# A change to a kernel

A Trainium2 kernel in raw Bass. Each change is traced through the code before it is run; then its result is given, and at the end why.

## The inputs

From the reference program:

~~~python
D_MODEL = 1024
BATCH = 1
SEQ = 256
DEPTH = 2
DEC_BATCH = 8
DEC_SEQ = 8
PAST_LEN = 2048
PAGE_SIZE = 128
POOL_GROUPS = 4
POOL_GROUP_DIM = 128
POOL_WIDTH = POOL_GROUPS * POOL_GROUP_DIM
POOL_WINDOWS = (2, 4, 8, 16)
POOL_BUF = max(POOL_WINDOWS) - 1
POOL_OUT_GROUP = D_MODEL // POOL_GROUPS
CONV_WIDTH = 512
CONV_KERNEL = 31
CONV_BUF = CONV_KERNEL - 1
DN_HEADS = 4
DN_DK = 128
DN_DV = 128
DN_QK = DN_HEADS * DN_DK
DN_V = DN_HEADS * DN_DV
QKV_WIDTH = 2 * DN_QK + DN_V
SHORT_KERNEL = 4
SHORT_BUF = SHORT_KERNEL - 1
CHUNK = 64
N_BRANCH = 3
POOL_OFF = 0
CONV_A_OFF = POOL_OFF + POOL_WIDTH
CONV_B_OFF = CONV_A_OFF + CONV_WIDTH
QKV_OFF = CONV_B_OFF + CONV_WIDTH
Z_OFF = QKV_OFF + QKV_WIDTH
DNA_OFF = Z_OFF + DN_V
DNB_OFF = DNA_OFF + DN_HEADS
GATE_OFF = DNB_OFF + DN_HEADS
IN_COLS = GATE_OFF + N_BRANCH * D_MODEL
D_FF = 2816
N_EXPERTS = 8
TOP_K = 2
D_FF_EXPERT = 1408
N_DENSE = (DEPTH + 1) // 2
N_MOE = DEPTH // 2
DEEPNORM_ALPHA = (2 * DEPTH) ** 0.25
~~~

The reference program's inputs, by name, type and shape:

~~~text
x_prompt: float32 [1, 256, 1024]
x_sample: float32 [8, 8, 1024]
state_pool: float32 [2, 8, 15, 512]
state_conv: float32 [2, 8, 30, 512]
state_qkv_conv: float32 [2, 8, 3, 1536]
state_delta: float32 [2, 8, 4, 128, 128]
w_in: float32 [2, 1024, 6664]
w_pool: float32 [2, 4, 128, 256]
pool_scale: float32 [2, 1024]
w_dw: float32 [2, 31, 512]
b_dw: float32 [2, 512]
conv_ln_g: float32 [2, 512]
conv_ln_b: float32 [2, 512]
w_conv_out: float32 [2, 512, 1024]
w_short: float32 [2, 4, 1536]
a_log: float32 [2, 4]
dt_bias: float32 [2, 4]
dn_norm_g: float32 [2, 128]
w_dn_out: float32 [2, 512, 1024]
w_out: float32 [2, 1024, 1024]
ln1_g: float32 [2, 1024]
ln1_b: float32 [2, 1024]
ffn_wg: float32 [1, 1024, 2816]
ffn_wu: float32 [1, 1024, 2816]
ffn_wd: float32 [1, 2816, 1024]
w_router: float32 [1, 1024, 8]
b_router: float32 [1, 8]
moe_wg: float32 [1, 8, 1024, 1408]
moe_wu: float32 [1, 8, 1024, 1408]
moe_wd: float32 [1, 8, 1408, 1024]
ln2_g: float32 [2, 1024]
ln2_b: float32 [2, 1024]
~~~

## The kernel

This version passes the check below. Parts that the changes do not touch are left out, as marked.

~~~python
import numpy as np
DEPTH, D, SEQ, NSEQ, TS = 2, 1024, 256, 8, 8
T = SEQ + NSEQ * TS
KT = D // 128
H = 4
CK, SK_, PB = 31, 4, 15
CB, SB = CK - 1, SK_ - 1
FT = 11
NE = 8
CAP = 128
ALPHA = (2 * DEPTH) ** 0.25
CHUNK = 64
# ... lines 13 to 30 left out
MG, MU, MD = 8, 8, FT
# ... lines 32 to 35 left out
PAR = {}
# ... lines 37 to 42 left out
CON = {}
# ... lines 44 to 51 left out
def build(nc, io):
# ... lines 53 to 56 left out
    ALU, ACT, AX = mybir.AluOpType, mybir.ActivationFunctionType, mybir.AxisListType
    ctx = ExitStack()
    with ctx:
        base = (nc.sbuf_base + 31) // 32 * 32
        def size(shape):
            return (int(np.prod(shape[1:])) * 4 + 31) // 32 * 32
        def lay(at, *plan):
            out = []
            for name, shape, dt in plan:
                assert base + at + size(shape) <= nc.sbuf_usable_end, (name, base + at + size(shape))
                out.append(nc.alloc_sbuf_tensor_at(name, shape, dt, offset=base + at))
                at += size(shape)
            return out + [at]
# ... lines 70 to 91 left out
        (qxp, qxs, qh, qT, kT, vT, Z, S, oT, tp, ts, TEMP) = lay(
            max(E1, E2), ("qxp", [128, 2, SB + SEQ], f32), ("qxs", [128, 2, NSEQ, SB + TS], f32),
            ("qh", [128, 12, NSEQ, SB], f32),
            ("qT", [128, H, T], f32), ("kT", [128, H, T], f32), ("vT", [128, H, T], f32), ("Z", [128, H, T], f32),
            ("S", [128, H, 128], f32), ("oT", [128, H, T], f32),
            ("tp", [128, 12, SB], f32), ("ts", [128, 12, NSEQ, SB], f32))
# ... lines 98 to 103 left out
        (vblk, _) = lay(E3 - size([1, 2, T]) - 4 * size([1, H, 128]), ("vblk", [64, NSEQ, 128], f32))
        (pw, _) = lay(max(E1, E2), ("pw", [128, 2, PB + SEQ], f32))
# ... lines 106 to 111 left out
        (gexp, _) = lay(HT, ("gexp", [128, NE, 128], f32))
# ... lines 113 to 115 left out
        (yh0, yl0, yh1, rk, rc, _) = lay(ACC + size([128, KT, T]), ("yh0", [128, D], f32r), ("yl0", [128, D], f32r),
                                         ("yh1", [128, D], f32r), ("rk", [128, 5, 3, NE], f32), ("rc", [128, 2, 3, NE, NE], f32))
        (yl1, _) = lay(SQAT, ("yl1", [128, D], f32r))
        assert size([1, D]) <= size([1, KT, NE]) + size([1, NE]) + size([1, 2, T]) + size([1, T])
        yh, yl = (yh0, yh1), (yl0, yl1)
        (sqx, _) = lay(sum(size(s) for s in ([1, NCON], [1, DEPTH, NPAR], [1, KT, T])), ("sqx", [128, KT, T], f32))
        XS = sum(size(s) for s in ([1, NCON], [1, DEPTH, NPAR], [1, KT, T]))
        (xeh, xel, xth, xtl, hTh, hTl, PT, Pm, E7) = lay(
            XS, ("xeh", [128, 2, KT, 2 * CAP], f32r), ("xel", [128, KT, 2 * CAP], f32r),
            ("xth", [128, 3, D], f32r), ("xtl", [128, 3, D], f32r),
            ("hTh", [128, FT, CAP], f32r), ("hTl", [128, FT, CAP], f32r),
# ... lines 127 to 132 stand in the diff
            return ctx.enter_context(nc.semaphore(name))
        def C(name, rows=128):
            o, w = CON[name]
            return con[0:rows, o:o + w]
        def ones(rows=128, n=128):
            return C("ones", rows).broadcast_to([rows, n])
        def picked(i):
            o, _ = CON["pick"]
# ... lines 141 to 143 left out
        def P(l, name, i=0):
            o, _ = PAR[name]
# ... lines 146 to 175 left out
        f_hhi, f_hlo, acc_init = sem("f_hhi"), sem("f_hlo"), sem("acc_init")
# ... lines 177 to 180 left out
        pos_done, flag_made, gate_made = sem("pos_done"), sem("flag_made"), sem("gate_made")
        xt_mm, xt_act, xt_dve = sem("xt_mm"), sem("xt_act"), sem("xt_dve")
        m_raw = [sem(f"m_raw{i}") for i in range(MRAW)]
# ... lines 184 to 189 stand in the diff
        m_yhi, m_ylo, m_sc, m_acc = sem("m_yhi"), sem("m_ylo"), sem("m_sc"), sem("m_acc")
        acc_ready = sem("acc_ready")
        block = ctx.enter_context(nc.Block())
        def rows(t):
            return 128 if t < 2 else 64
# ... lines 195 to 199 left out
        FIRST = [sum(len(groups_of(v)) for v in range(u)) for u in range(NU)]
# ... lines 201 to 203 left out
        def bank_free(eng, l, g):
            n = l * len(GROUPS) + g - 4
            if n >= 0:
                eng.wait_ge(*evicted(*divmod(n, len(GROUPS))))
# ... lines 208 to 260 left out
        def mwidth(i):
            return FUNIT if i < MG + MU else D
        def m_rest(n):
# ... lines 264 to 270 stand in the diff
        STEPS = []
        def whole(u):
# ... lines 273 to 329 left out
        def _(sp):
# ... lines 331 to 337 left out
            def load_experts(l):
                lo, hi = e_range(l)
                with sp.Fori(lo, hi) as e:
                    for i in range(FU):
                        sp.wait_ge(f_lo, e * FU + (i + 1))
                        k = KT if i < 2 * FT else FT
                        if l == 0:
                            o = i * UNIT if i < 2 * FT else 2 * FT * UNIT + (i - 2 * FT) * FUNIT
                            src = io["w_ffn"][bass.ds(e, 1), :, o:o + k * 128].rearrange("e p n -> p (e n)")
                            dst = fraw[:, i % 5, 0:k * 128]
                        else:
# ... lines 349 to 353 left out
                            src = w[:, o:o + k * n].rearrange("p (k n) -> p k n", n=n)[:, :, 128 * c:128 * c + 128]
                            dst = fraw[:, i % 5, 0:k * 128].rearrange("p (k n) -> p k n", n=128)
                        sp.dma_start(dst, src).then_inc(fraw_in[i % 5], 16)
            sp.dma_start(X[:, 0:4, :], io["x"][:, 0:4, :]).then_inc(xa_in, 16)
            for l in range(DEPTH):
                load_block(l, 0)
                if l == 0:
                    sp.dma_start(X[:, 4:8, :], io["x"][:, 4:8, :]).then_inc(xb_in, 16)
# ... lines 362 to 366 left out
                if l == 0:
                    for dst, src in ((con[:, :], io["con"]), (wrt[:, :, :], io["w_router"]), (brt[:, :], io["b_router"])):
                        sp.dma_start(dst, src).then_inc(con_in, 16)
                for dst, src in ((wab[:, :, :], io["w_ab"][l]), (cxs[:, :, :, :], io["st_conv"][l]),
                                 (pxs[:, :, :, :], io["st_pool"][l])):
                    sp.dma_start(dst, src).then_inc(state_in, 16)
                for b in range(2, NB):
                    load_block(l, b)
                    if b == (U_G + 20) // 2:
# ... lines 376 to 378 left out
                        for dst, src in ((io["o_conv_p"][l], cxp[:, :, SEQ:]), (io["o_conv_s"][l], cxs[:, :, :, :]),
                                         (io["o_pool_p"][l], pxp[:, :, SEQ:]), (io["o_pool_s"][l], pxs[:, :, :, :]),
                                         (io["o_qkv_p"][l], tp[:, :, :]), (io["o_qkv_s"][l], ts[:, :, :, :])):
                            sp.dma_start(dst, src).then_inc(out_done, 16)
# ... lines 383 to 408 left out
            for m in range(0, KT, 2):
                sp.wait_ge(aff_done, shifts(DEPTH, 1) - KT + m + 2)
                sp.dma_start(io["y"][:, m:m + 2, :], X[:, m:m + 2, :]).then_inc(out_done, 16)
            sp.wait_ge(out_done, (NOUT * DEPTH + KT // 2) * 16)
        @block.gpsimd
        def _(pool):
            def expert_rests(l):
                with pool.Fori(*e_range(l)) as e:
                    for i in range(FU):
                        w = UNIT if i < 2 * FT else FUNIT
                        pool.wait_ge(f_hi, e * FU + (i + 1))
                        pool.tensor_tensor(fl[:, i % 3, 0:w], fraw[:, i % 5, 0:w],
                                           fh[:, i % 3, 0:w].bitcast(f32), ALU.subtract).then_inc(f_lo, 1)
# ... lines 422 to 429 left out
            def tap(l, i, k):
                if k == 0:
                    return
                n = tap_at(l, i, k)
                pool.wait_ge(tap_made, n)
# ... lines 435 to 441 stand in the diff
                    r = rows(t)
                    pool.tensor_tensor(xs[0:r, t, :], xtl[0:r, t, :].bitcast(f32), xth[0:r, t, :].bitcast(f32),
                                       ALU.add).then_inc(tok_sum, 1)
                pool.dma_start(x_tok[0:1, :], xg[64:65, 2, :]).then_inc(tok_out, 16)
                for t in range(3):
                    pool.wait_ge(tok_sum, t + 1)
# ... lines 448 to 461 stand in the diff
                    pool.wait_ge(split_lo, x_split(l))
                for z in (cxp[:, :, 0:CB], pxp[:, :, 0:PB], qxp[:, :, 0:SB], ab[:, :, :]):
                    pool.memset(z, 0.0).then_inc(hist_zero, 1)
                for kind, x in STEPS:
                    if kind == "ptap":
                        tap(l, *x)
                    elif kind == "unit" and x > U_WO:
# ... lines 469 to 472 left out
                        pool.tensor_tensor(rstd[:, :], X[:, 0, :] if m == 1 else rstd[:, :], X[:, m, :], ALU.add)\
                            .then_inc(xsum, 1)
                if l == 0:
                    expert_rests(l)
# ... lines 477 to 484 stand in the diff
                        sums(f_dev, 8 + 8 * (1 + NE), fsum, 0)
                pool.sem_inc(acc_summed, 1)
        @block.scalar
        def _(act):
            steps = [0]
            def link(ins):
                steps[0] += 1
                ins.then_inc(ach, 1)
                act.wait_ge(ach, steps[0])
            def head(n):
# ... lines 495 to 501 left out
                act.activation(Wh[:, n % 3, :], raw[:, b % 3, u % 2, :], ACT.Copy).then_inc(w_hi, 1)
            def unit(l, u):
# ... lines 504 to 506 left out
                bank = gbank(l, FIRST[u])
                pr, sa = bank[:, 0:SEQ], bank[:, SEQ:T].rearrange("p (b t) -> p b t", b=NSEQ)
                if u < U_AB:
# ... lines 510 to 520 left out
                    act.activation(ts[:, u, :, :], sa[:, :, TS - SB:TS], ACT.Copy).then_inc(tails_done, 1)
                    act.activation(qxp[:, u % 2, SB:], pr, ACT.Copy)
                    act.activation(qxs[:, u % 2, :, SB:], sa, ACT.Copy).then_inc(evict_act, 1)
                elif u < U_POOL:
                    i = (u - U_AB) // 2
                    if (u - U_AB) % 2 == 0:
                        act.activation(cxp[:, i, CB:], pr, ACT.Copy, scale=0.5)
                        act.activation(cxs[:, i, :, CB:], sa, ACT.Copy, scale=0.5).then_inc(evict_act, 1)
                    else:
                        if i:
                            act.wait_ge(glu_done, l * 4 + i)
                        act.activation(std[:, :], bank[:, 0:T], ACT.Tanh, scale=0.5).then_inc(evict_act, 1)
                elif u < U_Z:
                    act.activation(pxp[:, u - U_POOL, PB:], pr, ACT.Copy)
                    act.activation(pxs[:, u - U_POOL, :, PB:], sa, ACT.Copy).then_inc(evict_act, 1)
                elif u < U_G:
# ... lines 537 to 540 left out
                    act.activation(sq[:, i % 2, :], bank[:, 0:T], ACT.Tanh, scale=0.5).then_inc(evict_act, 1)
                else:
                    act.activation(G[:, u - U_G, :], bank[:, 0:T], ACT.Tanh, scale=0.5).then_inc(evict_act, 1)
# ... lines 544 to 557 left out
            def tap(l, i, k):
# ... lines 559 to 564 left out
                dst = cacc[:, i, :] if k == 0 else G[:, 20 + n % 4, :]
# ... lines 566 to 576 left out
            def qact(l, i):
                dst = (qT, kT, vT)[i // 4][:, i % 4, :]
# ... lines 579 to 581 left out
                act.activation(yb[:, i % 2, :], dst, ACT.Tanh, scale=0.5).then_inc(qt_done, 1)
                if i < 8:
# ... lines 584 to 586 left out
                    act.activation(sq[:, i % 2, :], dst, ACT.Square).then_inc(sqr_done, 1)
# ... lines 588 to 590 left out
            def ab_part(l, stage):
                if stage == 0:
                    act.wait_ge(ab_made, l + 1)
                    act.activation(std[0:8, :], PS[6][0:8, 0:T], ACT.Copy).then_inc(ab_moved, 1)
# ... lines 595 to 605 left out
            def ln(l, w):
                k, n0 = 8, ln_at(l, w)
                src = (None, X, acc)[w]
# ... lines 609 to 612 left out
                for m in range(k):
                    act.wait_ge(ln_cent, n0 + m + 1)
                    act.activation(sqx[:, m, :], src[:, m, :], ACT.Square).then_inc(ln_sq, 1)
# ... lines 616 to 618 left out
                if (l, w) == (DEPTH - 1, 2):
                    for m in range(k):
                        act.wait_ge(ln_norm, n0 + m + 1)
                        act.activation(X[:, m, :], X[:, m, :], ACT.Identity, bias=P(l, "ln2_b", m)).then_inc(aff_done, 1)
# ... lines 623 to 649 left out
            def dsplit(l):
                act.wait_ge(unit_done, l * NU + U_YP)
                for i in range(4):
                    act.wait_ge(d_made, l * 8 + 2 * i + 2)
                    act.activation(Xh[:, 4 + i, :], dif[:, i, :], ACT.Copy).then_inc(split_hi, 1)
            def csplit(l):
                for m in range(4):
                    act.wait_ge(csilu, l * 4 + m + 1)
                    act.activation(Xh[:, m, :], cacc[:, m, :], ACT.Copy, scale=0.5).then_inc(split_hi, 1)
            def delta(l, t, name):
# ... lines 660 to 687 left out
                elif name == "NT":
                    act.activation(NT[0:r, :, 0:r], b4[0:r], ACT.Copy).then_inc(inc, 1)
                elif name == "u":
                    if t < 2:
                        act.activation(uu[:, :, :], b4, ACT.Copy).then_inc(inc, 1)
                    else:
                        act.activation(uu[:, :, 0:r], b4, ACT.Copy).then_inc(inc, 1)
                elif name == "w":
                    act.activation(wT[:, :, 0:r], b4, ACT.Copy).then_inc(inc, 1)
                elif name == "v":
                    act.activation(vn[0:r, :, :], b[0:r, :].rearrange("p (h n) -> p h n", h=H), ACT.Copy).then_inc(inc, 1)
# ... lines 699 to 710 left out
            def rms(l, h):
                act.wait_ge(o_made, l * 4 + h + 1)
                act.activation(Xh[:, 4 + h, :], oT[:, h, :], ACT.Copy).then_inc(split_hi, 1)
            def mix(l, m):
                act.wait_ge(mix_done, l * 8 + m + 1)
                act.activation(Mh[:, m, :], G[:, m, :], ACT.Copy).then_inc(split_hi, 1)
            def fhead(e, i):
# ... lines 718 to 720 left out
                act.activation(fh[:, i % 3, 0:w], fraw[:, i % 5, 0:w], ACT.Copy).then_inc(f_hi, 1)
            def ffn(l):
                lo, hi = e_range(l)
                def hhead(e, j):
# ... lines 725 to 728 left out
                    act.activation(Hh[:, j, :], hf[:, j % 2, :], ACT.Copy).then_inc(f_hhi, 1)
# ... lines 730 to 750 left out
            def router(l):
                act.wait_ge(rt_made, 1)
                act.activation(std[0:8, :], PS[6][0:8, 0:T], ACT.Copy).then_inc(rt_moved, 1)
            def gates_everywhere():
                for t in range(3):
                    for half in range(2):
                        act.wait_ge(gb_done, 2 * t + half + 1)
                        act.activation(gbc[:, 4 * half:4 * half + 4, cols(t)],
                                       PS[6 + half][:, :].rearrange("p (e n) -> p e n", e=4)[:, :, 0:rows(t)], ACT.Copy)\
                            .then_inc(gb_copied, 1)
            def mhead(n):
                w = mwidth(n % MN)
                act.wait_ge(*m_loaded(n))
                if n >= MS:
# ... lines 765 to 788 stand in the diff
                        act.wait_ge(m_sc, 8 * (e // 2))
                    for c in range(2):
                        act.activation(yh[e % 2][:, 512 * c:512 * c + 512], PS[6 + c][:, :], ACT.Copy, scale=gslot[:, e:e + 1])\
                            .then_inc(m_yhi, 1)
                for n in range(MT):
                    e, i = divmod(n, MN)
# ... lines 795 to 798 left out
                    if (i == 4 and e == 0) or (i == 7 and e % 2 == 0 and e < NE - 2):
                        p = 0 if i == 4 else e // 2 + 1
                        act.wait_ge(m_gs, p + 1)
                        act.activation(gslot[:, 2 * p:2 * p + 2], PS[3][:, 0:4:2], ACT.Copy).then_inc(m_gsc, 1)
                    if i == MG - 1:
                        act.wait_ge(m_done, e * MN + MG)
# ... lines 805 to 807 left out
                    if i == 4 and e % 2:
                        act.wait_ge(m_pt, e // 2 + 1)
                        for j in range(2):
                            act.activation(PT[:, j, :], PS[3 + j][:, 0:T], ACT.Copy).then_inc(m_ptc, 1)
                    if i == MG + MU - 1:
                        for c in range(3):
                            k = min(4, FT - 4 * c)
                            act.wait_ge(m_t, e * 3 + (c + 1))
# ... lines 816 to 824 stand in the diff
                    act.wait_ge(xa_in if m < 4 else xb_in, 16)
                act.activation(Xh[:, m, :], X[:, m, :], ACT.Copy).then_inc(split_hi, 1)
                if m % 4 == 3:
                    head(m // 4)
            for l in range(DEPTH):
# ... lines 830 to 858 left out
                else:
                    router(l)
                    experts()
                    with act.If(overflow(act)):
                        act.wait_ge(m_acc, 4 * NE)
                        for m in range(KT):
                            act.activation(Xh[:, m, :], X[:, m, :], ACT.Copy).then_inc(split_hi, 1)
# ... lines 866 to 869 left out
        def _(pe):
# ... lines 871 to 937 left out
            def ln(l, w):
# ... lines 939 to 945 left out
                pe.matmul(PS[6][:, 0:T], ones(), rstd[:, :], start=True, stop=True).then_inc(ln_sum, 1)
# ... lines 947 to 950 left out
            def delta(l, t, name):
# ... lines 952 to 993 left out
                elif name in ("kt", "vt"):
# ... lines 995 to 997 left out
                    src = kT if name == "kt" else vT
# ... lines 999 to 1073 left out
                else:
                    h, half = int(name[1]), int(name[2])
                    if half == 0:
                        pe.wait_ge(vblk_made, l * 4 + h + 1)
                    ins = pe.matmul(b[:, :], kd[0:64, h, :], vblk[:, 4 * half:4 * half + 4, :], start=True, stop=True)
                ins.then_inc(dmm, 1)
# ... lines 1080 to 1086 stand in the diff
                    if q == 1:
                        router_tokens()
# ... lines 1089 to 1091 left out
            def gates_everywhere():
                for t in range(3):
                    pe.wait_ge(gx_made, t + 2)
                    for e in range(NE):
                        if e % 4 == 0 and t:
                            pe.wait_ge(gb_copied, 2 * t + e // 4 - 1)
                        ins = pe.matmul(PS[6 + e // 4][:, 128 * (e % 4):128 * (e % 4) + rows(t)], gexp[0:rows(t), e, :],
                                        C("ident", rows(t))[:, 0:rows(t)], start=True, stop=True)
                        if e % 4 == 3:
                            ins.then_inc(gb_done, 1)
            def experts():
# ... lines 1103 to 1126 stand in the diff
                        pe.wait_ge(m_tlo, 3 * e)
                    pe.wait_ge(m_p, 2 * p + 2)
                    if p < 2:
# ... lines 1130 to 1135 stand in the diff
                            ins = pe.matmul(PS[3][:, 2 * j:2 * j + 2], Pm[0:rows(t), p % 2, t, j, :].bitcast(f32),
                                            gate[0:rows(t), t, i:NE + 1:NE - i], start=(t == 0), stop=(t == 2))
# ... lines 1138 to 1145 left out
                def scatter(pair, m):
                    if m == 0:
                        pe.wait_ge(m_ylo, 4 * pair + 4)
                        pe.wait_ge(m_ptc, 2 * pair + 2)
                    elif m > 1:
                        pe.wait_ge(m_acc, 8 * pair + m - 1)
# ... lines 1152 to 1167 left out
                def last_up(e, rows_, xs):
                    for k in rows_:
                        pe.wait_ge(*m_rest(e * MN + MG + k))
                    for c in range(3):
# ... lines 1172 to 1174 left out
                        for k in rows_:
                            n, (xh, xl) = e * MN + MG + k, xs(k)
                            pe.matmul(o, xl, mh[:, n % MS, s], start=False, stop=False)
                            pe.matmul(o, xh, ml[:, n % MS, s], start=False, stop=False)
                            ins = pe.matmul(o, xh, mh[:, n % MS, s], start=False, stop=(k == MU - 1))
                            if c == 2:
# ... lines 1181 to 1210 stand in the diff
                        if k == 2 and e == 0:
                            slots(0, 0)
# ... lines 1213 to 1215 left out
                            scatter(e // 2 - 1, k - SCAT)
                    for k in range(SCAT, MU - 2):
# ... lines 1218 to 1234 stand in the diff
                        if k % 4 == 0:
                            pe.wait_ge(m_tlo, e * 3 + (k // 4 + 1))
                        wide(e * MN + MG + MU + k, PS[6:8], D, hTh[:, k, :], hTl[:, k, :], k == 0, k == MD - 1)
# ... lines 1238 to 1289 left out
        def _(dve):
# ... lines 1291 to 1295 left out
            def link(ins):
                dve.wait_ge(vch, step(ins))
            def seqs(ap):
                return ap.rearrange("p (b t) -> p b t", b=NSEQ)
            def qconv(l, i):
                dst = (qT, kT, vT)[i // 4][:, i % 4, :]
# ... lines 1302 to 1304 left out
                for k in range(SK_):
                    w = P(l, "w_short", SK_ * i + k)
                    for part in (0, 1):
                        src = qxp[:, s, k:k + SEQ] if part == 0 else qxs[:, s, :, k:k + TS]
# ... lines 1309 to 1319 left out
            def qact(l, i):
                dst = (qT, kT, vT)[i // 4][:, i % 4, :]
# ... lines 1322 to 1350 left out
            def pool(l, i, part):
# ... lines 1352 to 1354 left out
                src = pxp[:, i, :] if part == 0 else pxs[:, i, :, :]
# ... lines 1356 to 1376 left out
            def tap(l, i, k):
                w = P(l, "w_dw", CK * i + k)
                for part in (0, 1):
                    src = cxp[:, i, k:k + SEQ] if part == 0 else cxs[:, i, :, k:k + TS]
# ... lines 1381 to 1392 left out
            def ln(l, w):
                k, n0 = 8, ln_at(l, w)
                src = (None, X, acc)[w]
# ... lines 1396 to 1437 left out
            def acc_start(l):
                dve.wait_ge(aff_done, shifts(l, 2))
                dve.tensor_scalar(acc[:, :, :], X[:, :, :], ALPHA, None, ALU.mult).then_inc(acc_init, 1)
# ... lines 1441 to 1464 left out
            def delta(l, t, name):
# ... lines 1466 to 1478 left out
                if name[0] == "n":
                    i = int(name[1])
                    dst = (qT if i < 4 else kT)[:, i % 4, :]
# ... lines 1482 to 1525 left out
                elif name == "A":
                    link(dve.tensor_tensor(decT[0:r, :, 0:r], decT[0:r, :, 0:r], over(C("cum_" + p, r), H), ALU.mult))
                    dve.wait_ge(*read(l, 0, "n3"))
                    dst = eg[:, :, :] if t < 2 else wT[:, :, 64:128]
# ... lines 1530 to 1534 left out
                    link(dve.tensor_tensor(XX[0:r, :, 0:r], XX[0:r, :, 0:r], over(C("ident", r)[:, 0:r], H), ALU.add))
                    dve.wait_ge(*read(l, t, "NT"))
                    link(dve.tensor_tensor(YY[0:r, :, 0:r], NT[0:r, :, 0:r], lev(0, "lev0t"), ALU.mult))
                    dve.tensor_tensor(YY[0:r, :, 0:r], YY[0:r, :, 0:r], over(C("ident", r)[:, 0:r], H), ALU.add)\
# ... lines 1539 to 1549 left out
                elif name in ("p0", "p1"):
                    q = slice(64 * int(name[1]), 64 * int(name[1]) + 64)
                    dve.wait_ge(*read(l, t, "u"))
                    dve.tensor_tensor(vn[q, :, :], uu[q, :, :], b4[q], ALU.subtract).then_inc(inc, 1)
# ... lines 1554 to 1560 left out
                elif name == "p":
# ... lines 1562 to 1565 left out
                    dve.tensor_tensor(at[0], at[0], both[:, :, :, 0, :], ALU.subtract).then_inc(inc, 1)
# ... lines 1567 to 1571 left out
                elif name[0] == "s":
                    h, half = int(name[1]), int(name[2])
# ... lines 1574 to 1589 left out
            def wrest(n):
# ... lines 1591 to 1595 left out
                dve.tensor_tensor(Wl[:, n % 3, :], raw[:, b % 3, u % 2, :],
                                  Wh[:, n % 3, :].bitcast(f32), ALU.subtract).then_inc(w_lo, 1)
# ... lines 1598 to 1621 left out
            def mix(l, m):
                dve.wait_ge(split_hi, split(l, "m", m))
                dve.tensor_tensor(Ml[:, m, :], G[:, m, :], Mh[:, m, :].bitcast(f32), ALU.subtract).then_inc(split_lo, 1)
# ... lines 1625 to 1636 left out
            def ffn(l):
                lo, hi = e_range(l)
                def rest(e, j):
                    dve.wait_ge(f_hhi, e * FT + (j + 1))
                    dve.tensor_tensor(Hl[:, j, :], hf[:, j % 2, :], Hh[:, j, :].bitcast(f32), ALU.subtract).then_inc(f_hlo, 1)
                dve.wait_ge(acc_init, 1 if l == 0 else 3)
# ... lines 1643 to 1660 left out
                        dve.tensor_tensor(acc[:, m, :], acc[:, m, :], PS[(2 * FT + m) % 6][:, 0:T], ALU.add).then_inc(f_dev, 1)
                dve.wait_ge(f_dev, 8 + 8 * hi)
# ... lines 1663 to 1668 stand in the diff
                for t in range(3):
                    ins = dve.tensor_tensor(lg[0:rows(t), t, :], PS[7][0:rows(t), 8 * t:8 * t + 8], brt[0:rows(t), :], ALU.add)
                link(ins)
# ... lines 1672 to 1681 left out
                dve.tensor_tensor(ex, lg, mx.broadcast_to([128, 3, NE]), ALU.subtract).then_inc(rt_top, 1)
# ... lines 1683 to 1692 left out
            def gates_everywhere():
                for t in range(3):
                    if t:
                        dve.wait_ge(gb_done, 2 * t)
                    dve.tensor_copy(gexp[:, :, :], along(gate[:, t, 0:NE], 128)).then_inc(gx_made, 1)
            def mlo(n):
                w = mwidth(n % MN)
                dve.wait_ge(m_hi, n + 1)
# ... lines 1701 to 1725 stand in the diff
                    dve.tensor_copy(row[:, 2 * p:2 * p + 2], PS[3][:, 1:4:2]).then_inc(m_row, 1)
                def y_rest(e):
                    for c in range(2):
                        dve.wait_ge(m_yhi, 2 * e + c + 1)
                        s = slice(512 * c, 512 * c + 512)
                        dve.scalar_tensor_tensor(out=yl[e % 2][:, s], in0=PS[6 + c][:, :], scalar=gslot[:, e:e + 1],
                                                 in1=yh[e % 2][:, s].bitcast(f32), op0=ALU.mult, op1=ALU.subtract).then_inc(m_ylo, 1)
# ... lines 1733 to 1753 stand in the diff
                        y_rest(e - 1)
                    if n + 3 < MT and i != MG + MU - 1:
                        mlo(n + 3)
                    if SCAT <= i < SCAT + 8 and e and e % 2 == 0:
                        add(e // 2 - 1, i - SCAT)
                    if i in (3, 4) and e % 2 == 0 and e < NE - 2:
# ... lines 1760 to 1765 stand in the diff
                        dve.wait_ge(m_silu, e * 3 + 3)
                        for c in range(3):
                            if c < 2:
                                dve.wait_ge(m_up, 2 * e + c + 1)
                            else:
                                dve.wait_ge(m_done, e * MN + MG + MU)
# ... lines 1772 to 1774 left out
                        for c in range(3):
                            if c == 1:
                                mlo(n + 3)
                            k = min(4, FT - 4 * c)
                            dve.wait_ge(m_thi, e * 3 + (c + 1))
# ... lines 1780 to 1788 stand in the diff
                dve.wait_ge(m_acc, 4 * NE)
            for m in range(KT):
                dve.wait_ge(split_hi, m + 1)
                dve.tensor_tensor(Xl[:, m, :], X[:, m, :], Xh[:, m, :].bitcast(f32), ALU.subtract).then_inc(split_lo, 1)
# ... lines 1793 to 1854 left out
def _constants():
    i, j = np.arange(128)[:, None], np.arange(128)[None, :]
    out = np.zeros((128, NCON), np.float32)
    def put(name, a):
        o, w = CON[name]
        out[:a.shape[0], o:o + w] = a.reshape(a.shape[0], w)
    put("ident", (i == j).astype(np.float32))
    put("ones", np.ones((128, 1), np.float32))
    put("pick", np.tile((np.arange(15) == 7).astype(np.float32), (128, 1)))
    for p, n, c in (("p", 128, CHUNK), ("s", 64, TS)):
# ... lines 1865 to 1868 left out
        put("strict_" + p, (same & (a > b)).astype(np.float32))
        put("ind_" + p, (a // c == np.arange(8)[None]).astype(np.float32))
    lev = [((i >> (s + 1)) == (j >> (s + 1))) & ((i >> s) & 1 == 1) & ((j >> s) & 1 == 0) for s in range(6)]
    put("lev", np.stack(lev, 1).astype(np.float32))
    put("lev0t", lev[0].T.astype(np.float32))
# ... lines 1874 to 1880 stand in the diff
    return np.moveaxis(a.reshape(a.shape[:-1] + (-1, 128)), -1, 0)
def kernel(**inputs):
# ... lines 1883 to 1941 left out
    io = {k: nc.dram_tensor(k, v.shape, mybir.dt.from_np(v.dtype), kind="ExternalInput").ap() for k, v in arrays.items()}
    io |= {k: nc.dram_tensor(k, s, mybir.dt.float32, kind="ExternalOutput").ap() for k, s in outs.items()}
# ... lines 1944 to 1955 left out
~~~

## The check

Each version is built for the chip and then run in the instruction-level simulator with its race detector on. The run must end, and the outputs must be finite and agree with the reference within bounds. A version can fail by a data race, a semaphore race, a deadlock, NaN or inf, wrong values, a read of memory that it has not written, or a refusal by the build. The simulator fills memory that was never written with NaN and refuses most reads of bytes that still belong to an earlier tile.

## Change 1, to the kernel above

~~~diff
--- before.py
+++ after.py
@@ -127,6 +127,7 @@
             ("PT", [CAP, 2, T], f32r), ("Pm", [128, 2, 3, 2, CAP], f32r))
         assert E7 <= XS + 2 * size([1, KT, T]) + 12 * UNIT * 4
         (xg, xs, _) = lay(XS + size([1, 2, KT, 2 * CAP]) + size([1, KT, 2 * CAP]), ("xg", [128, 3, D], f32), ("xs", [128, 3, D], f32))
+        (xf, _) = lay(E7 - size([1, FT, CAP]) - size([1, 2, T]) - size([1, 2, 3, 2, CAP]), ("xf", [128, D], f32))
         x_tok = nc.dram_tensor("x_tok", (T + 1, D), f32).ap()
         PS = [ctx.enter_context(nc.psum_tensor(f"ps{i}", [128, 512], f32)) for i in range(8)]
         def sem(name):
@@ -184,6 +185,7 @@
         m_hi, m_lo, m_done, m_up = sem("m_hi"), sem("m_lo"), sem("m_done"), sem("m_up")
         m_p, m_pt, m_ptc, m_gs, m_gsc, m_row = sem("m_p"), sem("m_pt"), sem("m_ptc"), sem("m_gs"), sem("m_gsc"), sem("m_row")
         tok_zero, tok_sum, tok_out = sem("tok_zero"), sem("tok_sum"), sem("tok_out")
+        x0_mm, x0_moved = sem("x0_mm"), sem("x0_moved")
         xg_in = [sem(f"xg_in{j}") for j in range(2)]
         m_g, m_xea, m_xev = sem("m_g"), sem("m_xea"), sem("m_xev")
         m_silu, m_h, m_t, m_thi, m_tlo = sem("m_silu"), sem("m_h"), sem("m_t"), sem("m_thi"), sem("m_tlo")
@@ -264,7 +266,6 @@
             return m_lo, n + 1
         def m_loaded(n):
             return m_raw[n % MRAW], (n // MRAW + 1) * 16
-        XA0, XV0 = 6, 2
         def overflow(eng):
             eng.wait_ge(flag_made, 1)
             return eng.value_load(flag[0:1, 0:1], min_val=0, max_val=1) > 0
@@ -435,7 +436,7 @@
                 pool.wait_ge(tap_added, n - 1)
                 pool.tensor_tensor(cacc[:, i, :], cacc[:, i, :], G[:, 20 + n % 4, :], ALU.add).then_inc(tap_added, 1)
             def token_rows():
-                pool.wait_ge(m_g, 8)
+                pool.wait_ge(x0_mm, 2)
                 pool.memset(xg[64:65, 2, :], 0.0).then_inc(tok_zero, 1)
                 pool.wait_ge(tok_zero, 1)
                 for t in range(3):
@@ -448,14 +449,12 @@
                     pool.dma_start(x_tok[1 + 128 * t:1 + 128 * t + rows(t), :], xs[0:rows(t), t, :])\
                         .then_inc(tok_out, 16)
                 pool.wait_ge(tok_out, 64)
-            def fetch(pair):
-                pool.wait_ge(m_row, pair)
-                if pair > 1:
-                    pool.wait_ge(m_g, 8 + 2 * (2 * pair - 2))
-                for j in range(2):
-                    pool.indirect_dma_start(xg[:, j, :], None, x_tok[:, :],
-                                            bass.IndirectOffsetOnAxis(ap=row[:, 2 * pair + j:2 * pair + j + 1], axis=0))\
-                        .then_inc(xg_in[j], 16)
+            def fetch(e):
+                pool.wait_ge(m_row, e // 2 + 1)
+                if e > 2:
+                    pool.wait_ge(m_g, 2 * e - 2)
+                pool.indirect_dma_start(xg[:, e % 2, :], None, x_tok[:, :],
+                                        bass.IndirectOffsetOnAxis(ap=row[:, e:e + 1], axis=0)).then_inc(xg_in[e % 2], 16)
             pool.sem_inc(f_lo, 5)
             for l in range(DEPTH):
                 if l:
@@ -477,8 +476,8 @@
                     sums(f_dev, 8 + 8, asum, 0)
                 else:
                     token_rows()
-                    for pair in range(1, NE // 2):
-                        fetch(pair)
+                    for e in range(1, NE):
+                        fetch(e)
                     sums(m_acc, 4 * NE - 8, asum, KT - 1)
                     with pool.If(overflow(pool)):
                         expert_rests(l)
@@ -765,24 +764,24 @@
                     act.wait_ge(m_done, n - MS + 1)
                 act.activation(mh[:, n % MS, 0:w], mraw[:, n % MRAW, 0:w], ACT.Copy).then_inc(m_hi, 1)
             def experts():
+                def turned(e, n):
+                    act.wait_ge(m_g, 2 * e + n + 1)
+                    act.activation(xeh[:, 0, 4 * n:4 * n + 4, CAP * (e % 2):CAP * (e % 2) + CAP],
+                                   PS[n if e else 3 + n][:, :].rearrange("p (k n) -> p k n", k=4), ACT.Copy).then_inc(m_xea, 1)
                 for q in range(6):
-                    t, half = divmod(q, 2)
+                    half, t = divmod(q, 3)
                     act.wait_ge(xt_mm, q + 1)
                     act.activation(xth[0:rows(t), t, 512 * half:512 * half + 512], PS[q][0:rows(t), :], ACT.Copy)\
                         .then_inc(xt_act, 1)
                 mhead(2)
                 act.wait_ge(rt_top, 1)
                 act.activation(rk[:, 2], rk[:, 2], ACT.Exp).then_inc(rt_exp, 1)
+                for half in range(2):
+                    act.wait_ge(x0_mm, half + 1)
+                    act.activation(xf[:, 512 * half:512 * half + 512], PS[1 - half][:, :], ACT.Copy).then_inc(x0_moved, 1)
+                turned(0, 0)
+                turned(0, 1)
                 mhead(3)
-                for n in range(6):
-                    act.wait_ge(m_g, n + 1)
-                    dst = xeh[:, 0, 2 * n:2 * n + 2, :] if n < 4 else xel[:, 2 * n - 8:2 * n - 6, :]
-                    act.activation(dst, PS[(7, 6, 0, 1, 2, 3)[n]][:, :].rearrange("p (k n) -> p k n", k=2), ACT.Copy)\
-                        .then_inc(m_xea, 1)
-                def turned(e, n):
-                    act.wait_ge(m_g, 8 + 2 * e + n + 1)
-                    act.activation(xeh[:, 0, 4 * n:4 * n + 4, CAP * (e % 2):CAP * (e % 2) + CAP],
-                                   PS[n][:, :].rearrange("p (k n) -> p k n", k=4), ACT.Copy).then_inc(m_xea, 1)
                 def y_head(e):
                     act.wait_ge(m_done, (e + 1) * MN)
                     if e >= 2:
@@ -816,9 +815,9 @@
                             act.activation(hTh[:, 4 * c:4 * c + k, :],
                                            PS[3 + c][:, 0:128 * k].rearrange("p (k n) -> p k n", k=k), ACT.Copy)\
                                 .then_inc(m_thi, 1)
-                        if e < NE - 2:
-                            turned(e, 0)
-                            turned(e, 1)
+                        if e < NE - 1:
+                            turned(e + 1, 0)
+                            turned(e + 1, 1)
                 y_head(NE - 1)
             for m in range(KT):
                 if m % 4 == 0:
@@ -1080,7 +1079,7 @@
             def router(l):
                 eight(wrt, PS[6], shifts(l, 2) - KT, rt_made)
                 for q in range(6):
-                    t, half = divmod(q, 2)
+                    half, t = divmod(q, 3)
                     for k in range(4):
                         ins = pe.transpose(PS[q][0:rows(t), 128 * k:128 * k + 128], X[:, 4 * half + k, cols(t)], C("ident"))
                     ins.then_inc(xt_mm, 1)
@@ -1103,24 +1102,27 @@
                 pe.wait_ge(gx_made, 1)
                 for t in range(3):
                     for s in range(t + 1):
-                        pe.matmul(PS[7][0:rows(t), 8 * t:8 * t + 8],
-                                  C("upto", rows(s))[:, 0:rows(t)] if s == t else ones(rows(s), rows(t)),
-                                  rk[0:rows(s), 3, s, :], start=(s == 0), stop=(s == t))
+                        ins = pe.matmul(PS[7][0:rows(t), 8 * t:8 * t + 8],
+                                        C("upto", rows(s))[:, 0:rows(t)] if s == t else ones(rows(s), rows(t)),
+                                        rk[0:rows(s), 3, s, :], start=(s == 0), stop=(s == t))
+                ins.then_inc(pos_done, 1)
                 for s in range(3):
-                    ins = pe.matmul(PS[7][:, 32:40], ones(rows(s)), rk[0:rows(s), 3, s, :], start=(s == 0), stop=(s == 2))
+                    ins = pe.matmul(PS[6][:, 0:8], ones(rows(s)), rk[0:rows(s), 3, s, :], start=(s == 0), stop=(s == 2))
                 ins.then_inc(pos_done, 1)
-                def gather(bank, src, pair, n):
-                    for k in range(2):
-                        f = 256 * n + 128 * k
-                        for t in range(3):
-                            ins = pe.matmul(bank[:, 256 * k:256 * k + 256], src[0:rows(t), t, f:f + 128],
-                                            Pm[0:rows(t), pair % 2, t, :, :].rearrange("p a n -> p (a n)"),
-                                            start=(t == 0), stop=(t == 2))
-                    ins.then_inc(m_g, 1)
-                def turn_next(e, n):
+                def gather_first(half):
+                    pe.wait_ge(m_p, 1)
+                    pe.wait_ge(xt_act, 3 * half + 3)
+                    pe.wait_ge(xt_dve, 3 * half + 3)
+                    for t in range(3):
+                        o, r, f = PS[1 - half][:, :], rows(t), slice(512 * half, 512 * half + 512)
+                        pe.matmul(o, Pm[0:r, 0, t, 0, :], xtl[0:r, t, f], start=(t == 0), stop=False)
+                        ins = pe.matmul(o, Pm[0:r, 0, t, 0, :], xth[0:r, t, f], start=False, stop=(t == 2))
+                    ins.then_inc(x0_mm, 1)
+                def turn(e, n):
                     for k in range(4):
                         f = 512 * n + 128 * k
-                        ins = pe.transpose(PS[n][:, 128 * k:128 * k + 128], xg[:, e % 2, f:f + 128], C("ident"))
+                        ins = pe.transpose(PS[n if e else 3 + n][:, 128 * k:128 * k + 128],
+                                           xg[:, e % 2, f:f + 128] if e else xf[:, f:f + 128], C("ident"))
                     ins.then_inc(m_g, 1)
                 def slots(e, p):
                     if e:
@@ -1130,6 +1132,7 @@
                         pe.wait_ge(gate_made, 1)
                     if p == 1:
                         pe.wait_ge(m_gsc, 1)
+                        pe.wait_ge(m_row, 1)
                     for j in range(2):
                         i = 2 * p + j
                         for t in range(3):
@@ -1181,30 +1184,34 @@
                                 ins.then_inc(m_done, 1)
                         if c < 2:
                             ins.then_inc(m_up, 1)
-                pe.wait_ge(m_p, 2)
-                pe.wait_ge(xt_act, 6)
-                for n in range(8):
-                    if n >= 2:
-                        pe.wait_ge(xt_dve, n - 1 if n < 4 else 6)
-                    gather(PS[(7, 6, 0, 1, 2, 3, 4, 5)[n]], xth if n < 4 else xtl, 0, n % 4)
+                for half in range(2):
+                    gather_first(half)
+                for half in range(2):
+                    pe.wait_ge(x0_moved, half + 1)
+                    turn(0, half)
                 for e in range(NE):
                     h = slice(CAP * (e % 2), CAP * (e % 2) + CAP)
-                    if e <= NE - 2:
-                        pe.wait_ge(m_xea, XA0 + 2 * e)
-                        pe.wait_ge(m_xev, XV0 + 2 * e)
+                    if e:
+                        pe.wait_ge(m_xea, 2 * e + 2)
+                        pe.wait_ge(m_xev, 2 * e + 2)
                     if e:
                         pe.wait_ge(m_silu, e * 3)
                     def fed(k):
                         return xeh[:, 0, k, h], xel[:, k, h]
                     for k in range(8 + SCAT):
+                        if not e and k in (0, 4):
+                            pe.wait_ge(m_xea, k // 4 + 1)
+                            pe.wait_ge(m_xev, k // 4 + 1)
                         if k < MG:
                             wide(e * MN + k, PS[0:3], FUNIT, *fed(k), k == 0, k == MG - 1)
                         else:
+                            if k == MG and not e:
+                                pe.wait_ge(flag_made, 1)
                             if k == MG and e % 2:
                                 pe.wait_ge(m_ptc, 2 * (e // 2) + 2)
                             elif k == MG and e < NE - 2:
                                 pe.wait_ge(m_gsc, e // 2 + 2)
-                                pe.wait_ge(m_row, e // 2 + 1)
+                                pe.wait_ge(m_row, e // 2 + 2)
                             wide(e * MN + k, PS[3:6], FUNIT, *fed(k - MG), k == MG, False)
                         if k == 2 and e % 2:
                             places_turned(e)
@@ -1218,17 +1225,17 @@
                         wide(e * MN + MG + k, PS[3:6], FUNIT, *fed(k), False, False)
                     last_up(e, (MU - 2, MU - 1), fed)
                     for c in range(3):
-                        if c == 2 and e < NE - 2:
+                        if c == 2 and e < NE - 1:
                             pe.wait_ge(m_silu, e * 3 + 3)
-                            pe.wait_ge(xg_in[e % 2], 16 * (e // 2 + 1))
-                            turn_next(e, 0)
+                            pe.wait_ge(xg_in[(e + 1) % 2], 16 * (e // 2 + 1))
+                            turn(e + 1, 0)
                         pe.wait_ge(m_h, e * 3 + (c + 1))
                         for k in range(4 * c, min(4 * c + 4, FT)):
                             ins = pe.transpose(PS[3 + c][:, 128 * (k % 4):128 * (k % 4) + 128], sg1[:, 128 * k:128 * k + 128],
                                                C("ident"))
                         ins.then_inc(m_t, 1)
-                    if e < NE - 2:
-                        turn_next(e, 1)
+                    if e < NE - 1:
+                        turn(e + 1, 1)
                     pe.wait_ge(m_ylo, 2 * e)
                     pe.wait_ge(m_acc, 8 * (e // 2))
                     for k in range(MD):
@@ -1663,6 +1670,8 @@
             def router(l):
                 lg, mx, ex, cnt = rk[:, 0], rk[:, 1, :, 0:1], rk[:, 2], rk[:, 3]
                 link(dve.memset(rk[:, :, :, :], 0.0))
+                dve.memset(posm[:, :, :], 0.0)
+                dve.tensor_copy(gate[:, :, NE], C("tok"))
                 mlo(0)
                 mlo(1)
                 dve.wait_ge(rt_done, 1)
@@ -1701,25 +1710,21 @@
                 dve.tensor_tensor(ml[:, n % MS, 0:w], mraw[:, n % MRAW, 0:w],
                                   mh[:, n % MS, 0:w].bitcast(f32), ALU.subtract).then_inc(m_lo, 1)
             def experts(l):
-                mlo(2)
-                dve.wait_ge(pos_done, 1)
-                dve.tensor_copy(gate[:, :, NE], C("tok"))
-                link(dve.memset(posm[:, :, :], -1.0))
-                for t in range(3):
-                    r = rows(t)
-                    link(dve.tensor_tensor(posm[0:r, t, 0:NE], PS[7][0:r, 8 * t:8 * t + 8], rk[0:r, 3, t, :], ALU.mult))
-                    link(dve.tensor_scalar(posm[0:r, t, 0:NE], posm[0:r, t, 0:NE], 1.0, None, ALU.subtract))
-                link(dve.tensor_reduce(rk[:, 1, 0, 0:1], PS[7][:, 32:40], AX.X, ALU.max))
-                dve.tensor_scalar(flag[:, :], rk[:, 1, 0, 0:1], CAP + 0.5, None, ALU.is_gt).then_inc(flag_made, 1)
+                def x_rest(half):
+                    for t in range(3):
+                        q, s = 3 * half + t, slice(512 * half, 512 * half + 512)
+                        dve.wait_ge(xt_act, q + 1)
+                        dve.tensor_tensor(xtl[0:rows(t), t, s], PS[q][0:rows(t), :], xth[0:rows(t), t, s].bitcast(f32),
+                                          ALU.subtract).then_inc(xt_dve, 1)
                 def places(e):
                     for t in range(3):
                         ins = dve.tensor_scalar(Pm[:, e // 2 % 2, t, e % 2, :], C("slot"), posm[:, t, e:e + 1], None,
                                                 ALU.is_equal)
                     ins.then_inc(m_p, 1)
                 def turned(e, n):
-                    dve.wait_ge(m_xea, XA0 + 2 * e + n + 1)
+                    dve.wait_ge(m_xea, 2 * e + n + 1)
                     own = slice(CAP * (e % 2), CAP * (e % 2) + CAP)
-                    dve.tensor_tensor(xel[:, 4 * n:4 * n + 4, own], PS[n][:, :].rearrange("p (k n) -> p k n", k=4),
+                    dve.tensor_tensor(xel[:, 4 * n:4 * n + 4, own], PS[n if e else 3 + n][:, :].rearrange("p (k n) -> p k n", k=4),
                                       xeh[:, 0, 4 * n:4 * n + 4, own].bitcast(f32), ALU.subtract).then_inc(m_xev, 1)
                 def slot_rows(p):
                     dve.wait_ge(m_gsc, p + 1)
@@ -1733,21 +1738,20 @@
                 def add(pair, m):
                     dve.wait_ge(m_sc, 8 * pair + m + 1)
                     dve.tensor_tensor(acc[:, m, :], acc[:, m, :], PS[6 + m % 2][:, 0:T], ALU.add).then_inc(m_acc, 1)
+                x_rest(0)
+                dve.wait_ge(pos_done, 1)
+                dve.tensor_tensor(posm[:, 0:2, 0:NE], PS[7][:, 0:16].rearrange("p (t e) -> p t e", t=2), rk[:, 3, 0:2, :], ALU.mult)
+                link(dve.tensor_tensor(posm[0:64, 2, 0:NE], PS[7][0:64, 16:24], rk[0:64, 3, 2, :], ALU.mult))
                 places(0)
+                x_rest(1)
+                dve.wait_ge(pos_done, 2)
+                link(dve.tensor_reduce(rk[:, 1, 0, 0:1], PS[6][:, 0:8], AX.X, ALU.max))
+                dve.tensor_scalar(flag[:, :], rk[:, 1, 0, 0:1], CAP + 0.5, None, ALU.is_gt).then_inc(flag_made, 1)
+                mlo(2)
+                turned(0, 0)
+                turned(0, 1)
                 places(1)
-                for q in range(6):
-                    t, half = divmod(q, 2)
-                    s = slice(512 * half, 512 * half + 512)
-                    dve.wait_ge(xt_act, q + 1)
-                    dve.tensor_tensor(xtl[0:rows(t), t, s], PS[q][0:rows(t), :], xth[0:rows(t), t, s].bitcast(f32),
-                                      ALU.subtract).then_inc(xt_dve, 1)
                 gate_weights()
-                for n in (6, 7):
-                    dve.wait_ge(m_g, n + 1)
-                    dve.tensor_copy(xel[:, 2 * n - 8:2 * n - 6, :], PS[n - 2][:, :].rearrange("p (k n) -> p k n", k=2))\
-                        .then_inc(m_xev, 1)
-                acc_start(l)
-                dve.wait_ge(acc_init, 2)
                 for n in range(MT):
                     e, i = divmod(n, MN)
                     if i == 0 and e:
@@ -1760,6 +1764,11 @@
                         if e:
                             dve.wait_ge(m_pt, e // 2)
                         places(e + 2 + i - 3)
+                    if n == 4:
+                        slot_rows(0)
+                    if n == 5:
+                        acc_start(l)
+                        dve.wait_ge(acc_init, 2)
                     if i == 7 and e % 2 == 0 and e < NE - 2:
                         slot_rows(e // 2 + 1)
                     if i == MG + MU - 1:
@@ -1780,9 +1789,9 @@
                             dve.tensor_tensor(hTl[:, 4 * c:4 * c + k, :],
                                               PS[3 + c][:, 0:128 * k].rearrange("p (k n) -> p k n", k=k),
                                               hTh[:, 4 * c:4 * c + k, :].bitcast(f32), ALU.subtract).then_inc(m_tlo, 1)
-                        if e < NE - 2:
-                            turned(e, 0)
-                            turned(e, 1)
+                        if e < NE - 1:
+                            turned(e + 1, 0)
+                            turned(e + 1, 1)
                 y_rest(NE - 1)
                 for m in range(8):
                     add(NE // 2 - 1, m)
@@ -1874,7 +1883,7 @@
     put("invcnt", np.tile(np.concatenate([1.0 / np.minimum(np.arange(16) + 1, w) for w in WINDOWS]).astype(np.float32), (128, 1)))
     put("upto", (i <= j).astype(np.float32))
     put("tok", i + 128 * np.arange(3)[None, :] + 1)
-    put("slot", np.tile(np.arange(128, dtype=np.float32), (128, 1)))
+    put("slot", np.tile(np.arange(1, 129, dtype=np.float32), (128, 1)))
     put("before", np.tile((np.arange(NE)[None, :] < np.arange(NE)[:, None]).astype(np.float32).ravel(), (128, 1)))
     return out
 def _tiles(a):
~~~

### Trace

1. The hunks in order.
 - `xf` [128, D] is new, placed back from E7. `x0_mm` and `x0_moved` are new; `XA0`, `XV0` go.
 - Pool: `token_rows` waits `x0_mm` 2. `fetch` goes per expert, 1 to 7, with slot `e % 2` of `xg`.
 - Act: the q order becomes half-major. The six m_g copies go; `xf` copies and `turned(0, n)` come; later turns are for e+1.
 - PE: the transposes follow the new q order, totals move to PS[6], and `pos_done` rises twice. `gather_first` and `turn` replace the gathers. `slots` gains an `m_row` wait, and k == MG gains a `flag_made` wait and a changed `m_row` count.
 - DVE: `posm` memset and `gate[:, :, NE]` move into `router`; `posm` is 1-based. `slot_rows(0)` is added at n 4 and `acc_start` moves to n 5. The constant "slot" becomes 1..128.

2. Where is `xf`? The plan ends hTl, PT, Pm, E7. E7 minus 1408·4, 640·4 and 1536·4 bytes is the start of hTl. `xf` needs 4096 bytes and hTl has 5632, so it stays inside. hTl is first written at the end of expert 0, after PE read `xf` in `turn(0, *)`: DVE `turned(0, 1)` waits `m_xea` 2, which Act gives after `m_g` 2. Act writes `xf` after `x0_mm`, behind all the PE work that used this region in earlier phases. No overlap in time.

3. q order: PE, Act and DVE all now use half = q // 3, t = q % 3. `x_rest(half)` uses q = 3·half + t and waits `xt_act` q+1. Consistent.

4. Positions. PE writes PS[7] columns 0 to 24, then `pos_done` 1, then PS[6] columns 0 to 8, then `pos_done` 2. DVE reads PS[7] after 1 while PE is in PS[6], another bank. Could PS[6] still be under Act's read for `std`? PE has waited `gx_made` 1; DVE made it after logits in PS[7], which come from the tokens that were made after that move. The connecting lines are left out in part, but the chain runs through `rt_moved`. Closed so far as printed.

5. `posm` values. The inclusive count times the 0/1 choice gives 1..n, or 0 if not chosen. Slots are 1..128, so 0 never matches and 129 upward never matches. Rows 64 to 127 at t = 2 keep the memset 0. The memset and the first product are not linked, but a later `link` on the same in-order engine covers them; DVE is strict FIFO and a linked later instruction's increment follows the earlier ones. `rk[:, 3, 0:2, :]` and PS[7][:, 0:16] are both [128, 2, 8], with a single PSUM input. Legal. Whether `posm` or `gate` shares bytes with something live at router time lies in left-out layout lines.

6. `gather_first(0)`: waits `m_p` 1, `xt_act` 3, `xt_dve` 3, and writes PS[1]. Banks 0 to 2 were read by both Act and DVE by then. `gather_first(1)` waits 6 and 6 and writes PS[0]. Each group has start at t = 0 low part and stop at t = 2 high part, one bank each, 512 columns. Output is slot rows × 512 features of x, low plus high. Act reads PS[1 - half] after `x0_mm` half+1 into the matching half of `xf`. Right values.

7. `turn(0, n)` waits `x0_moved` n+1, writes PS[3], PS[4]; their x_rest readers (q 3, 4) are behind `xt_dve` 6. `wide` k = 0 on PS[0:3] comes after `x0_moved` 2, so PS[0] and PS[1] are free. k = 0 needs `m_xea` and `m_xev` 1, which covers feature tiles 0..3; k = 4 needs 2, covering 4..7.

8. Does the start-up cycle? Act: six copies, mhead(2), Exp, then `x0_mm`. DVE: router with `rt_top`, x_rest(0), posm, places(0), x_rest(1), flag, mlo(2) (needs `m_hi` 3, given), turned(0). PE: positions, gathers, turns. Act's mhead(3) moved behind turned(0); DVE first needs `m_hi` 4 at n = 0. No ring.

9. Slots. `slots(0, 0)` at k = 2 needs `m_p` 2, from places(1) before the loop, and writes PS[3], whose turned(0, 0) readers are covered by the k = 0 waits. Act copies at i = 4, giving `m_gsc` 1. DVE at n = 4 does places(3), then `slot_rows(0)`, which waits `m_gsc` 1, so the two do not read the bank together. `slots(0, 1)` waits `m_p` 4, which already needs DVE at n = 4, one statement before the new `m_row` 1. Does the new wait deadlock? No: slot_rows(0) needs only Act's `m_gsc` 1, which `slots(0, 0)` feeds.

10. Counts of `m_row`: slot_rows(0) 1, slot_rows(1) at n = 7 gives 2, at e = 2 3, at e = 4 4. PE at k = MG, e = 0, 2, 4 waits 2, 3, 4. Pool fetch(1) waits 1, fetch(2), fetch(3) 2, fetch(7) 4. All match.

11. `fetch` reuse. Slot e % 2 was last read by turn(e-2), finished at `m_g` 2(e-2)+2 = 2e-2. fetch(3) waits 4, fetch(7) 12. fetch(1) and fetch(2) write over `xth` rows, whose last readers were the PE gathers (`x0_mm` 2) and the Pool sums (`tok_sum` 3). `token_rows` ends at `tok_out` 64, so `xg[64:65, 2]` and x_tok are settled.

12. PE waits `xg_in[(e+1) % 2]` at 16·(e//2+1). e = 0: expert 1, index 1, 16. e = 1: expert 2, index 0, 16. e = 3: expert 4, index 0, 32. e = 6: expert 7, index 1, 64 after experts 1, 3, 5, 7. One fetch per semaphore is outstanding at a time, because fetch(e) waits the turn of e-2, itself behind its arrival.

13. `m_g`, `m_xea`, `m_xev`: expert e gives 2e+1 and 2e+2. Expert 7 waits 16, and turns for e+1 run to e = 6, giving 16. turn(e+1) writes PS[0], PS[1] after `m_silu` 3e+3, so the gate banks are read. The xeh/xel half of e+1 was last used by expert e-1, earlier on PE, whose MATMULs the Trainium skill says complete in program order.

14. PS[6] and PS[7] are next written in the down product of expert 0. PE has waited `flag_made` 1 at k = MG, which follows the reduce of PS[6] and the posm reads of PS[7]. Here the removed `m_p`/`m_xea` ordering is replaced by a printed line.

15. `acc_start` at n = 5: the first add is for pair 0 at e = 2, later on the same queue and after `acc_init` 2. The old position had no other printed reader of acc between.

16. Forecast: nothing found breaks. The riskiest new access is PE overwriting PS[3] in `slots(0, 1)` beside DVE's `slot_rows(0)` read, closed by `pe.wait_ge(m_row, 1)`. The remaining doubt is the unseen placement of `posm` and `gate`. The version is expected to pass.

Verdict before the run: it passes the check (chance of passing: 84 in 100).

### Result

The version passed the check. It also gave the right result on a Trainium2 chip.

## Why change 1 passed

A near version failed with a data race:

~~~text
PsumBankConflict: PSUM bank conflict (core 0): DVE READ(ps7) and the earlier PE WRITE(ps7) both use PSUM bank 7, partitions 0-31, and nothing orders them: the earlier instruction is PE instruction #5768 and engine DVE is only synchronized with PE instructions through #5766.
Prior Instruction I-11820 :  PE Matmult out=[dt.float32@ps7_set+32:[[512, 128], [1, 8]]] in=[dt.float32@rk_125_set+80:[[120, 128], [1, 8]], dt.float32@con_49_set+128:[[2019, 128], [0, 128]]] start_tensor_calc=False stop_tensor_calc=False tile_size=(128, 128) tile_position=(0, 0) 
[cut]
~~~

From that version to this one:

~~~diff
--- before.py
+++ after.py
@@ -779,5 +779,5 @@
                 for half in range(2):
                     act.wait_ge(x0_mm, half + 1)
-                    act.activation(xf[:, 512 * half:512 * half + 512], PS[0 if half else 6][:, :], ACT.Copy).then_inc(x0_moved, 1)
+                    act.activation(xf[:, 512 * half:512 * half + 512], PS[1 - half][:, :], ACT.Copy).then_inc(x0_moved, 1)
                 turned(0, 0)
                 turned(0, 1)
@@ -1108,5 +1108,5 @@
                 ins.then_inc(pos_done, 1)
                 for s in range(3):
-                    ins = pe.matmul(PS[7][:, 32:40], ones(rows(s)), rk[0:rows(s), 3, s, :], start=(s == 0), stop=(s == 2))
+                    ins = pe.matmul(PS[6][:, 0:8], ones(rows(s)), rk[0:rows(s), 3, s, :], start=(s == 0), stop=(s == 2))
                 ins.then_inc(pos_done, 1)
                 def gather_first(half):
@@ -1115,5 +1115,5 @@
                     pe.wait_ge(xt_dve, 3 * half + 3)
                     for t in range(3):
-                        o, r, f = PS[0 if half else 6][:, :], rows(t), slice(512 * half, 512 * half + 512)
+                        o, r, f = PS[1 - half][:, :], rows(t), slice(512 * half, 512 * half + 512)
                         pe.matmul(o, Pm[0:r, 0, t, 0, :], xtl[0:r, t, f], start=(t == 0), stop=False)
                         ins = pe.matmul(o, Pm[0:r, 0, t, 0, :], xth[0:r, t, f], start=False, stop=(t == 2))
@@ -1206,4 +1206,6 @@
                             wide(e * MN + k, PS[0:3], FUNIT, *fed(k), k == 0, k == MG - 1)
                         else:
+                            if k == MG and not e:
+                                pe.wait_ge(flag_made, 1)
                             if k == MG and e % 2:
                                 pe.wait_ge(m_ptc, 2 * (e // 2) + 2)
@@ -1744,5 +1746,5 @@
                 x_rest(1)
                 dve.wait_ge(pos_done, 2)
-                link(dve.tensor_reduce(rk[:, 1, 0, 0:1], PS[7][:, 32:40], AX.X, ALU.max))
+                link(dve.tensor_reduce(rk[:, 1, 0, 0:1], PS[6][:, 0:8], AX.X, ALU.max))
                 dve.tensor_scalar(flag[:, :], rk[:, 1, 0, 0:1], CAP + 0.5, None, ALU.is_gt).then_inc(flag_made, 1)
                 mlo(2)
~~~

The place most easily broken is the moment after the first `pos_done`. DVE waits `pos_done` 1 and reads PS[7] columns 0:24 into `posm`, while PE goes straight on to the totals matmuls. In this version those totals go to `PS[6][:, 0:8]`, so DVE's read and PE's writes use different banks.

The near version put the totals in `PS[7][:, 32:40]`. Its message names a DVE read of ps7 against PE #5768, a matmul into ps7+32, with DVE synchronized only through #5766. That instruction is neither first nor last of its group (`start_tensor_calc=False`, `stop_tensor_calc=False`), so it is likely the s = 1 totals matmul, and #5766 the last position matmul. The columns are disjoint, but the rule counts banks: the message says so, and the Trainium skill's PSUM page says the same per bank and quadrant, with an error on the chip (that version's chip run: not run).

Moving the totals to PS[6] forces one more move. `gather_first` leaves PS[6] for `PS[1 - half]`, whose earlier readers are covered by `pe.wait_ge(xt_act, 3 * half + 3)` and the matching `xt_dve` wait, and Act copies from the same banks. `pe.wait_ge(flag_made, 1)` holds PE's later PS[6] writes behind the reduce; the `m_xev` wait at k = 0 already does so, since DVE's `turned(0, 0)` follows the linked reduce, so this line states the order rather than creating it.

The trace in hindsight. Step 4 decided it: DVE reads PS[7] after `pos_done` 1 while PE is in PS[6], "another bank", which is what the near version lacked. Steps 6 and 14 closed the moves that follow from it. Step 16 put the greatest risk at `slots(0, 1)` beside `slot_rows(0)`; that is closed as stated, but the near version's run points to step 4's place. Step 4's chain to the `std` copy, step 13's reading of `m_silu`, and step 2's earlier users of the `xf` bytes rested partly on left-out lines, as did the doubt in step 5 about where `posm` and `gate` lie. The pass settles these for the simulator, and the chip run gave the right result.

To carry over. When one semaphore step is split so that a reader starts earlier, check whether the producer's next matmuls write the same PSUM bank, even in other columns, and follow the users of any bank they are moved to.
